# A change to a kernel

A Trainium2 kernel in raw Bass. Each change is traced through the code before it is run; then its result is given, and at the end why.

## The inputs

From the reference program:

~~~python
D_MODEL = 1024
BATCH = 1
SEQ = 512
DEPTH = 1
HEAD_DIM = 64
N_HEADS = 8
N_KV_HEADS = 2
GROUP = N_HEADS // N_KV_HEADS
WINDOW = 128
BLOCK = 128
ATTN_SCALE = HEAD_DIM ** -0.5
ATTN_WIDTH = N_HEADS * HEAD_DIM
KV_WIDTH = N_KV_HEADS * HEAD_DIM
CONV_GROUPS = 8
CONV_WIDTH = CONV_GROUPS * 64
CONV_K = 3
IN_WIDTH = ATTN_WIDTH + 2 * KV_WIDTH + 3 * CONV_WIDTH + 2 * D_MODEL
D_FF = 2816
FFN_CONV_K = 3
NORM_EPS = 1e-5
DEPTH_2 = 2
CHUNK = 64
MIX_WIDTH = D_MODEL
ATT_HEADS = 8
ATT_HEAD_DIM = 64
ATT_WIDTH = ATT_HEADS * ATT_HEAD_DIM
LEFT_CHUNKS = 8
BAND = (LEFT_CHUNKS + 1) * CHUNK
REL_CLIP = 256
RET_HEADS = 4
RET_HEAD_DIM = 128
RET_WIDTH = RET_HEADS * RET_HEAD_DIM
SPLIT_WIDTHS = (ATT_WIDTH, ATT_WIDTH, ATT_WIDTH, ATT_WIDTH,
                RET_WIDTH, RET_WIDTH, RET_WIDTH, RET_WIDTH)
IN_WIDTH_2 = sum(SPLIT_WIDTHS)
EPS = 1e-6
ROPE_BASE = 10000.0
NEG_INF = -1e30
_drawn_inputs = setup_inputs
def setup_inputs(seed=0):
    out = dict(first_inputs(seed))
    for name, value in second_inputs(seed + 1).items():
        if name != "x":
            out[name + "_2"] = value
    return out
def setup_inputs(seed=0):
    import zlib
    import numpy as np
    out = dict(_drawn_inputs(seed))
    spreads = {}
    factors = {'sinks': 7.599, 'ffn_norm': 2.922, 'rel_bias_2': 8.0, 'final_gain_2': 2.867}
    for name, (base, spread) in spreads.items():
        noise = np.random.default_rng([zlib.crc32(name.encode()), seed]).standard_normal(out[name].shape)
        drawn = base * np.exp(spread * noise) if base else spread * noise
        out[name] = __import__('jax').numpy.asarray(drawn.astype(out[name].dtype))
    for name, factor in factors.items():
        out[name] = (out[name] * factor).astype(out[name].dtype)
    return out
~~~

## The kernel

This version passes the check below. Parts that the changes do not touch are left out, as marked.

~~~python
from contextlib import ExitStack
import numpy as np
import concourse.bass as bass
from concourse import mybir
F32 = mybir.dt.float32
F32R = mybir.dt.float32r
I32 = mybir.dt.int32
ALU = mybir.AluOpType
ACT = mybir.ActivationFunctionType
P = 128
SEQ = 512
NB = SEQ // P
D = 1024
KT = D // P
# ... lines 15 to 22 left out
IN1, BRANCH, OUT1, UP, DOWN = 0, 34, 42, 50, 94
# ... lines 24 to 26 left out
IN1_TILES = [0, 1, 2, 3, 4, 5, 6, 7, 10, 11, 14, 15, 8, 9, 12, 13, 16, 17] + list(range(18, 34))
# ... lines 28 to 43 left out
FIRST_UNITS = 4
def main_bank(u):
    if FIRST_UNITS <= u < FIRST_UNITS + 3:
# ... lines 47 to 74 left out
def two_pi_parts(scale):
    rest, parts = 2 * np.pi * scale, []
    for _ in range(5):
# ... lines 78 to 82 left out
def two_blocks_kernel(
    nc, x, mix_norm, w_in, b_in, sinks, conv_w, w_attn_branch, w_conv_branch, w_out, ffn_norm, w_up,
    ffn_conv_w, w_down, final_norm, positions_2, norm_gain_2, w_in_2, w_out_2, rel_bias_2,
    final_gain_2, out,
):
# ... lines 88 to 99 left out
    mean = keep("mean", [P, P], F32)
# ... lines 101 to 103 left out
    raw = keep("raw", [P, 2, 8, 256], F32)
    w_hi = keep("w_hi", [P, 4, 8, P], F32R)
    w_lo = keep("w_lo", [P, 4, 8, P], F32R)
    h = keep("h", [P, KT, SEQ], F32)
    x_hi = keep("x_hi", [P, KT, SEQ], F32R)
    x_lo = keep("x_lo", [P, KT, SEQ], F32R)
# ... lines 110 to 136 left out
    x_rows = at("x_rows", [P, NB, D], F32, 0)
# ... lines 138 to 188 left out
    out_rows = at("out_rows", [P, NB, D], F32, 28)
    gain_row = at("gain_row", [P, D], F32, 76)
    main = [nc.alloc_psum_tensor(f"main{i}", [P, SEQ], F32) for i in range(4)]
    aux = [nc.alloc_psum_tensor(f"aux{i}", [P, SEQ], F32) for i in range(4)]
    all_banks = main + aux
# ... lines 194 to 205 left out
    turned_banks = (aux[2], main[3])
    def spans(steps, blocks):
        at, placed = 0, []
        for t, b in steps:
            width = P * len(blocks(b))
            placed.append((t, b, blocks(b), slice(at, at + width)))
            at += width
        return placed
    rounds1 = [spans(steps, lambda b: list(range(max(b - 1, 0), b + 1))) for steps in ROUNDS1]
    rounds2 = [spans(steps, lambda b: list(range(b + 1))) for steps in ROUNDS2]
    def mixed_tile(tile, steps):
        (t, b), (t_last, b_last) = steps[0], steps[-1]
        if t != t_last:
            return tile[:, t:t_last + 1, b * P:(b + 1) * P]
        return tile[:, t, :].rearrange("p (b s) -> p b s", s=P)[:, b:b_last + 1:max(b_last - b, 1), :]
    def block_of(tile, b):
        return tile[:, b * P:(b + 1) * P]
    def key_rows(head):
        return sum_sq[:, head % 2, 0:STATES * P]
    def states(head):
        return squares[:, head % 2, 0:STATES * P]
    def sem(name):
        return nc.alloc_semaphore(name)
    half_loaded = [sem("half_loaded0"), sem("half_loaded1")]
    half_hi = sem("half_hi")
    half_lo = sem("half_lo")
    x_loaded = [sem(f"x_loaded{i}") for i in range(4)]
    mix_loaded = sem("mix_loaded")
    vec_loaded = sem("vec_loaded")
    raw_loaded = [sem("raw_loaded0"), sem("raw_loaded1")]
    bias_loaded = sem("bias_loaded")
    band_stored = sem("band_stored")
    rel_loaded = sem("rel_loaded")
    const_loaded = sem("const_loaded")
    out_stored = sem("out_stored")
    hi_ready = sem("hi_ready")
# ... lines 242 to 247 stand in the diff
    x_turned = sem("x_turned")
    h_ready = sem("h_ready")
    band_ready = sem("band_ready")
    x_hi_ready = sem("x_hi_ready")
    x_ready = sem("x_ready")
    sq_ready = sem("sq_ready")
    sq_added = sem("sq_added")
    final_added = sem("final_added")
    norm_summed = sem("norm_summed")
    norm_inverted = sem("norm_inverted")
    root_ready = sem("root_ready")
    diagonal_ready = sem("diagonal_ready")
    factor_spread = sem("factor_spread")
    factor_ready = sem("factor_ready")
# ... lines 262 to 330 left out
    class Steps:
# ... lines 332 to 334 left out
        def then(self, instruction):
            self.n += 1
            instruction.then_inc(self.semaphore, 1)
# ... lines 338 to 350 left out
    def tile_rows(w, k0, kn, c0, cn):
        return w[k0 * P:(k0 + kn) * P, c0:c0 + cn].rearrange("(k p) c -> p k c", p=P)
# ... lines 353 to 358 left out
    def raw_unit(u):
        if in_rows(u):
            return raw[:, u // 2 % 2, 4 * (u % 2):4 * (u % 2) + 4, :].rearrange("p r (a c) -> p (r a) c", a=2)
        return raw[:, u // 2 % 2, :, (u % 2) * P:(u % 2 + 1) * P]
    def weight_rows(u, k):
        return [w[:, u % 4, 4 * (k % 2):4 * (k % 2) + 4, :].rearrange("p r c -> p (r c)")
                for w in (w_hi, w_lo)]
# ... lines 366 to 368 left out
    def _(sp):
        def panel(n, first, second):
            if n >= 2:
                sp.wait_ge(lo_ready, 2 * n - 2)
            load(n % 2, first, second)
        def load(slot, first, second):
            sp.dma_start(raw[:, slot, 0:4, :], first).then_inc(raw_loaded[slot], 16)
            sp.dma_start(raw[:, slot, 4:8, :], second).then_inc(raw_loaded[slot], 16)
        def projection(n, w, c0):
            panel(n, tile_rows(w, 0, 4, c0, 256), tile_rows(w, 4, 4, c0, 256))
        def x_chunk(c):
            sp.dma_start(x_rows[:, :, 256 * c:256 * c + 256],
                         x[0, :, 256 * c:256 * c + 256].rearrange("(b p) d -> p b d", p=P))\
                .then_inc(x_loaded[c], 16)
        def small_loads():
            rows = lambda v: v.rearrange("(t p) -> t p", p=P)
            sp.dma_start(vec_rows[C_BIN:C_FFN, :], rows(b_in[0])).then_inc(vec_loaded, 16)
            sp.dma_start(vec_rows[C_FFN:C_FIN, :], rows(ffn_norm[0])).then_inc(vec_loaded, 16)
            sp.dma_start(vec_rows[C_FIN:C_GAIN, :], rows(final_norm)).then_inc(vec_loaded, 16)
            sp.dma_start(vec_rows[C_GAIN:C_FGAIN, :],
                          norm_gain_2.rearrange("l (t p) -> (l t) p", p=P)).then_inc(vec_loaded, 16)
            sp.dma_start(vec_rows[C_FGAIN:C_CONV, :], rows(final_gain_2)).then_inc(vec_loaded, 16)
            sp.dma_start(vec_rows[C_CONV:N_COLS, :],
                          conv_w[0].rearrange("j (t p) -> (j t) p", p=P)).then_inc(vec_loaded, 16)
            sp.dma_start(tap_rows[:], ffn_conv_w[0].rearrange("j (t c) -> (j t) c", c=P)
                          .rearrange("(a p) c -> p a c", a=2)).then_inc(vec_loaded, 16)
            sp.dma_start(sink_cols[:], sinks.to_broadcast((P, 8))).then_inc(vec_loaded, 16)
# ... lines 396 to 405 stand in the diff
        x_chunk(1)
# ... lines 407 to 412 stand in the diff
            projection(i, w_in[0], IN1_TILES[2 * i] * P)
            if i == 6:
                sp.wait_ge(band_ready, 1)
                sp.dma_start(band_rows, band[:]).then_inc(band_stored, 16)
        for i in range(4):
            panel(BRANCH // 2 + i, tile_rows(w_attn_branch[0], 0, 4, 256 * i, 256),
                  tile_rows(w_conv_branch[0], 0, 4, 256 * i, 256))
        for i in range(4):
            projection(OUT1 // 2 + i, w_out[0], 256 * i)
        with sp.Fori(0, FF_PASSES) as i:
            counts = snapped(sp, [4 * i + UP - 2, 4 * i + UP])
            columns = snapped(sp, [256 * i, 256 * i + D_FF])
            for part in range(2):
                halves = [w_up[0][512 * j:512 * j + 512, bass.ds(columns[part], 256)]
                          .rearrange("(k p) c -> p k c", p=P) for j in range(2)]
                sp.wait_ge(lo_ready, counts[part])
                load((UP // 2 + part) % 2, *halves)
        for i in range(11):
            pair = []
            for j in (2 * i, 2 * i + 1):
                half, k = j // 11, 2 * (j % 11)
                rows = tile_rows(w_down[0], k, 2, 512 * half, 512)
                pair.append(rows.rearrange("p k (c n) -> p k c n", c=2))
            n = DOWN // 2 + i
            sp.wait_ge(lo_ready, 2 * n - 2)
            for j in range(2):
                dst = raw[:, n % 2, 4 * j:4 * j + 4, :].rearrange("p (k c) n -> p k (c n)", c=2)
                src = pair[j].rearrange("p k c n -> p k (c n)")
                sp.dma_start(dst, src).then_inc(raw_loaded[n % 2], 16)
        def rows_panel(n, w, pair, column):
            sp.wait_ge(lo_ready, 2 * n - 2)
            for e in range(2):
                sp.dma_start(raw[:, n % 2, 4 * e:4 * e + 4, :].rearrange("p (k r) c -> p k (r c)", k=2),
                             tile_rows(w, 2 * (pair + e), 2, column, 512)).then_inc(raw_loaded[n % 2], 16)
# ... lines 447 to 457 left out
        sp.wait_ge(rotated, 8 * LAYERS)
        sp.dma_start(gain_row[:], final_gain_2.rearrange("(a d) -> a d", a=1).to_broadcast((P, D)))\
            .then_inc(gain_loaded, 16)
        for b in range(NB):
            rows = slice(b * P, (b + 1) * P)
            sp.wait_ge(right_ready, b + 1)
            sp.dma_start(out[0, rows, 512:], out_rows[:, b, 512:]).then_inc(out_stored, 16)
            sp.wait_ge(left_ready, b + 1)
            sp.dma_start(out[0, rows, 0:512], out_rows[:, b, 0:512]).then_inc(out_stored, 16)
        sp.wait_ge(out_stored, 32 * NB)
    @block.tensor
    def _(pe):
        def products(u, bank, rows, right_hi, right_lo, first, last, waits=None):
            for j, r in enumerate(rows):
                if waits:
                    waits(j)
                hi, lo = w_hi[:, u % 4, r, :], w_lo[:, u % 4, r, :]
                pe.matmul(bank, hi, right_hi[j], start=first and j == 0, stop=False)
                pe.matmul(bank, hi, right_lo[j], start=False, stop=False)
                done = pe.matmul(bank, lo, right_hi[j], start=False, stop=last and j == len(rows) - 1)
            return done
        def operands_wait(u):
            pe.wait_ge(lo_ready, u + 1)
            if last_use(u) is not None:
                pe.wait_ge(bank_empty, emptied(last_use(u)))
        def project(u, phase, between=None, hi=x_hi, lo=x_lo, ready=x_ready, wait=False):
            operands_wait(u)
            bank = all_banks[main_bank(u)][:]
            for k in range(KT):
                if wait:
                    pe.wait_ge(ready, KT * phase + k + 1)
                done = products(u, bank, [k], [hi[:, k, :]], [lo[:, k, :]], k == 0, k == KT - 1)
                if k == KT - 1:
                    done.then_inc(unit_done, 1)
                if between:
                    between(k + 1)
        def sum_tokens(column, *squared):
            for b in range(NB):
                for j, tile in enumerate(squared):
                    done = pe.matmul(aux[3][:, column + b:column + b + 1], tile[:, b * P:(b + 1) * P],
                                     mean[:, 0:1], start=j == 0, stop=j == len(squared) - 1)
            return done
        def sum_norm(count, norms=1):
            pe.wait_ge(sq_added, count)
            if norms == 2:
                pe.wait_ge(final_added, KT)
            for which in range(norms):
                done = sum_tokens(NB * which, sum_sq[:, which, :])
            done.then_inc(norm_summed, 1)
# ... lines 507 to 511 left out
        def spread_factor(index):
            pe.wait_ge(diagonal_ready, index + 1)
            if index == 3:
                pe.wait_ge(factor_ready, 3)
            spread_diagonal().then_inc(factor_spread, 1)
# ... lines 517 to 520 left out
        def mix(n, spans, value, turned):
# ... lines 522 to 524 left out
            for step, (t, b, blocks, columns) in enumerate(spans):
                for j, kb in enumerate(blocks):
                    for half in range(2):
                        rows = slice(64 * half, 64 * half + 64)
                        column = columns.start + j * P
                        done = pe.matmul(aux[3][rows, step * P:(step + 1) * P], value(t, kb, half),
# ... lines 531 to 541 left out
        def score(n, spans, queries, keys):
            for t, b, blocks, columns in spans:
                query = queries[:, t, b * P:(b + 1) * P]
                key = keys(t)[:, blocks[0] * P:(blocks[-1] + 1) * P]
                for half in range(2):
                    if n >= 1 and columns.start == 0:
                        pe.wait_ge(peaked, 2 * n - 1 + half)
                    rows = slice(64 * half, 64 * half + 64)
                    done = pe.matmul(aux[half][:, columns], query[rows], key[rows], start=True, stop=True)
                    if columns == spans[-1][3]:
                        done.then_inc(scored, 1)
        def attention_slot(r, first, rounds, queries, keys, value, soft, turned):
            if 2 <= r < len(rounds) + 2:
                turn(first + r - 2, r - 2, rounds[r - 2], soft)
            if r < len(rounds):
# ... lines 557 to 567 stand in the diff
        def turn_x(k):
            pe.wait_ge(x_loaded[k // 2], 16)
            if k == 3:
                pe.wait_ge(cols_ready, 1)
            if k >= 4:
                pe.wait_ge(h_ready, k - 3)
            for b in range(NB):
# ... lines 575 to 596 stand in the diff
        pe.transpose(aux[0][:, 0:N_COLS], vec_rows[:], ident[0:N_COLS, 0:N_COLS])
        for a in range(2):
            done = pe.transpose(aux[0][:, 128 + 66 * a:194 + 66 * a], tap_rows[:, a, :],
                                ident[0:66, 0:66])
        done.then_inc(vec_turned, 1)
        for u, k in ((0, 6), (1, 6), (0, 7), (1, 7), (2, 6), (2, 7), (3, 6), (3, 7)):
            first_products(u, k)
        def slot1(r):
            if r == 0:
                pe.wait_ge(v_ready, 1)
            if r == 2:
                pe.wait_ge(bank_empty, emptied(ATT1 - 1))
            attention_slot(r, 0, rounds1, q1, lambda t: k_twice[:, t // 2, :],
                           lambda t, kb, half: v_rows[:, kb, t // 2, :], soft1, turned1)
        sum_norm(KT)
        pe.wait_ge(cols_ready, 2)
        for u in range(IN1 + FIRST_UNITS, BRANCH):
            def between(k, u=u):
                if k == 4 and u == 5:
                    spread_factor(0)
                if k == 4 and ATT1 <= u < ATT1 + len(ROUNDS1) + 3:
                    slot1(u - ATT1)
            project(u, 0, between)
            if u == 8:
                pe.wait_ge(biased, 6)
                turn_v()
        for u in range(BRANCH, OUT1):
            operands_wait(u)
            if u == BRANCH:
                pe.wait_ge(attn_ready, 4)
                pe.wait_ge(conv_ready, 4)
                pe.wait_ge(mixed_read, len(ROUNDS1))
            products(u, main[u % 4][:], range(4), [attn_hi[:, k, :] for k in range(4)],
                     [attn_lo[:, k, :] for k in range(4)], True, True)
            products(u, aux[u % 4][:], range(4, 8), [conv_hi[:, k, :] for k in range(4)],
                     [conv_lo[:, k, :] for k in range(4)], True, True).then_inc(unit_done, 1)
# ... lines 633 to 643 stand in the diff
            for part in range(4):
                u = UP + part
                pe.wait_ge(lo_ready, weights[part])
                pe.wait_ge(bank_empty, banks[part])
                products(u, main[u % 4][:], range(KT), [x_hi[:, k, :] for k in range(KT)],
                         [x_lo[:, k, :] for k in range(KT)], True, True).then_inc(unit_done, 1)
        for u in range(DOWN, IN2):
            panel, c = divmod(u - DOWN, 2)
            pe.wait_ge(lo_ready, u + 1)
            for j in (2 * panel, 2 * panel + 1):
                half, k = j // 11, 2 * (j % 11)
                if half == 1 and k == 0 and c == 0:
                    pe.wait_ge(bank_empty, emptied(DOWN - 1))
                pe.wait_ge(g_ready, k + 2)
                for ch in range(2):
                    bank = (main if half else aux)[2 * c + ch][:]
                    done = products(u, bank, [4 * (j % 2) + ch, 4 * (j % 2) + 2 + ch],
# ... lines 661 to 669 left out
        for layer in range(LAYERS):
# ... lines 671 to 740 left out
            def value_products(u, b, k):
                bank = main[b][:]
                hi, lo = weight_rows(u, k)
                x, rest = [t[:, k, b * P:(b + 1) * P] for t in (x_hi, x_lo)]
                pe.matmul(bank, x, hi, start=k == 0, stop=False)
                pe.matmul(bank, rest, hi, start=False, stop=False)
                return pe.matmul(bank, x, lo, start=False, stop=k == KT - 1)
            for i in range(VALUE_UNITS):
                u, pair = u0 + i, (2 * (i % 4), 2 * (i % 4) + 1)
                pe.wait_ge(lo_ready, u + 1)
                whole = i % 4 in (0, 3)
                for k in pair:
                    if i < 4:
                        pe.wait_ge(x_ready, KT * (2 + layer) + (k + 1 if layer else 4 if k < 4 else 8))
# ... lines 755 to 757 left out
                if whole:
                    for b in range(NB):
                        if i % 4 == 0:
                            pe.wait_ge(bank_empty, emptied(u - 4 + b))
                        for k in pair:
# ... lines 763 to 766 left out
                if i == 1:
                    sum_norm((3 + layer) * KT, 2 - layer)
                if i == 3:
                    spread_factor(2 + 2 * layer)
                if i == 5 and layer == 0:
                    spread_factor(3)
                if layer == LAYERS - 1 and i >= TURN_H:
                    turn_h(i - TURN_H)
            for i in range(VALUE_UNITS, 32):
                u = u0 + i
                def between(k, i=i):
                    if 8 * i + k in ATT2_SLOTS:
                        slot2(ATT2_SLOTS.index(8 * i + k))
                    if k % 4 == 0 and 2 * i + k // 4 - 1 >= 43:
                        ret_slot(2 * i + k // 4 - 1 - 43)
                project(u, 2 + layer, between)
                if layer == LAYERS - 1 and TURN_H <= i < TURN_H + KT:
                    turn_h(i - TURN_H)
            if layer < LAYERS - 1:
                for u in (u0 + 32, u0 + 33):
                    operands_wait(u)
                    for k in range(KT - 1):
                        if u == u0 + 32:
                            pe.wait_ge(y_ready, KT * layer + k + 1)
                        products(u, main[u % 4][:], [k], [y_hi[:, k, :]], [y_lo[:, k, :]], k == 0, False)
# ... lines 792 to 794 left out
                for u in (u0 + 32, u0 + 33):
                    products(u, main[u % 4][:], [KT - 1], [y_hi[:, KT - 1, :]], [y_lo[:, KT - 1, :]],
                             False, True).then_inc(unit_done, 1)
                for i in range(2, 8):
                    project(u0 + 32 + i, layer, hi=y_hi, lo=y_lo)
        def row_products(v, b, k):
            u, bank = ROWS + v, (main if v < 4 else aux)[b][:]
            hi, lo = weight_rows(u, k)
            y, rest = [t[:, k, b * P:(b + 1) * P] for t in (y_hi, y_lo)]
            pe.matmul(bank, y, hi, start=k == 0, stop=False)
            pe.matmul(bank, rest, hi, start=False, stop=False)
            return pe.matmul(bank, y, lo, start=False, stop=k == KT - 1)
        for v in range(6):
            pe.wait_ge(lo_ready, ROWS + v + 1)
# ... lines 809 to 818 left out
        pe.wait_ge(lo_ready, UNITS)
# ... lines 820 to 824 left out
    def _(act):
        steps = Steps(act, scalar_step)
# ... lines 827 to 830 left out
        act.wait_ge(ident_ready, 1)
        preload(ACT.Copy)
        def split(u, loaded=None, done=None):
# ... lines 834 to 836 left out
            act.wait_ge(raw_loaded[n % 2], 32 * (n // 2 + 1) - 16 if loaded is None else loaded)
            if u >= 4:
                act.wait_ge(unit_done, u - 3 if done is None else done)
            act.activation(w_hi[:, u % 4, :, :], raw_unit(u), ACT.Copy).then_inc(hi_ready, 1)
        def input_tile(n, k, gain):
            act.activation(x_hi[:, k, :], h[:, k, :], ACT.Copy, scale=gain).then_inc(x_hi_ready, 1)
# ... lines 843 to 857 left out
        def spread(index, target):
            act.wait_ge(factor_spread, index + 1)
            act.activation(target, aux[3][:], ACT.Copy).then_inc(factor_ready, 1)
        def exps(n, r, spans, soft, sinks=False):
            for half in range(2):
                act.wait_ge(peak_ready, 2 * n + half + 1)
                for step, (t, b, blocks, columns) in enumerate(spans):
                    which = (slice(None), n % 2, half, slice(step, step + 1))
# ... lines 866 to 868 left out
                    block = soft(r, half)[:, columns]
                    done = act.activation(block, block, ACT.Exp, bias=neg_peak[which],
                                          accum_out=total[which])
                done.then_inc(exp_ready, 1)
        def copy_turned(n, spans, turned):
            if n >= 2:
                act.wait_ge(mixed, n - 1)
            width = spans[-1][3].stop
            for half in range(2):
                act.wait_ge(probs_turned, 2 * n + half + 1)
                done = act.activation(turned[:, half, 0:width], turned_banks[half][:, 0:width], ACT.Copy)
            done.then_inc(turned_ready, 1)
        def attention_slot(r, first, rounds, soft, turned, sinks):
            if 2 <= r < len(rounds) + 2:
# ... lines 883 to 893 stand in the diff
                .then_inc(x_hi_ready, 1)
        def square_x(k):
            act.wait_ge(h_ready, k + 1)
# ... lines 897 to 912 stand in the diff
        act.wait_ge(cols_ready, 2)
        split(4)
        split(5)
        norm_root(0, 1)
        split(6)
        split(7)
        spread(0, factor[:])
        def slot1(r):
            attention_slot(r, 0, rounds1, soft1, turned1, True)
        def attn_round(t):
            act.wait_ge(mixed_read, 2 * t + 2)
            act.activation(attn_hi[:, t, :], q1[:, t, :], ACT.Copy).then_inc(attn_hi_ready, 1)
        for u in range(IN1, BRANCH):
            tile = IN1_TILES[u]
# ... lines 927 to 929 left out
            if u >= FIRST_UNITS:
                split(u + 4)
            bias = cols[:, C_BIN + tile:C_BIN + tile + 1]
            if u < 6:
                act.wait_ge(bank_empty, u + 1)
                row = q1[:, u, :] if u < 4 else k_raw[:] if u == 4 else v_raw[:]
                if u == 4:
                    steps.then(act.activation(row, row, ACT.Identity, bias=bias))
                    steps.settle()
                    for g in range(2):
                        for half in range(2):
                            done = act.activation(k_twice[64 * half:64 * half + 64, g, :],
                                                  k_raw[64 * g:64 * g + 64, :], ACT.Copy)
# ... lines 943 to 945 left out
            if u == 9:
                act.wait_ge(v_turned, 1)
                turned_v = aux[3][:].rearrange("p (b g d) -> p b g d", b=NB, g=2)
                act.activation(v_rows[:], turned_v, ACT.Copy).then_inc(v_ready, 1)
# ... lines 950 to 953 left out
            if u in (11, 12, 17, 18):
                t = (11, 12, 17, 18).index(u)
                act.wait_ge(conv_made, t + 1)
                act.activation(conv_hi[:, t, :], conv_f[:], ACT.Copy).then_inc(conv_hi_ready, 1)
# ... lines 958 to 967 left out
        for u in range(BRANCH, OUT1):
# ... lines 969 to 974 left out
            act.activation(merged_hi[:, m, :], gates[:, m, :], ACT.Copy).then_inc(merged_hi_ready, 1)
        for u in range(OUT1, UP):
# ... lines 977 to 986 left out
        def finish_value(part, k, count):
            act.wait_ge(g_made, count)
            act.activation(g_hi[:, bass.ds(k, 1), :].rearrange("p k s -> p (k s)"), val_y[:, part, :],
                           ACT.Copy).then_inc(g_hi_ready, 1)
        def feed_forward(i, first):
            units = snapped(act, [4 * i + UP + j for j in range(5)])
            panels = snapped(act, [32 * i + 32 * ((UP + 4 + 2 * j) // 4 + 1) - 16 for j in range(2)])
# ... lines 994 to 998 left out
            steps.then(act.activation(last_taps[:], pass_taps(slice(2, 3), i), ACT.Copy))
            for part in range(4):
                u = UP + part
# ... lines 1002 to 1010 left out
                act.activation((gate_y if part < 2 else val_y)[:, part % 2, :],
                               up_in[:, part % 2, 2:SEQ + 2], ACT.Copy,
# ... lines 1013 to 1028 left out
        for u in range(DOWN, IN2):
# ... lines 1030 to 1037 left out
            if panel in (5, 10):
                n0 = (0 if panel == 5 else 4) + 2 * c
                for n in (n0, n0 + 1):
                    k = DOWN_ORDER[n]
                    act.wait_ge(bank_empty, DOWN + n + 1)
                    act.activation(x_hi[:, k, :], h[:, k, :], ACT.Copy, scale=gg[:, k:k + 1])\
                        .then_inc(x_hi_ready, 1)
# ... lines 1045 to 1048 left out
        for layer in range(LAYERS):
# ... lines 1050 to 1052 left out
            def ret_slot(r, layer=layer):
                head, phase = divmod(r, 4)
                n = 4 * layer + head
                if phase >= 1 and head < RET_HEADS:
                    act.wait_ge(ret_state_made, STATES * n + phase)
                    act.activation(block_of(states(head), phase - 1), aux[1][:, 0:P], ACT.Copy)\
# ... lines 1059 to 1069 left out
                if phase == 0 and head >= 2:
                    act.wait_ge(ret_turned, n - 1)
                    act.activation(rq[:, head - 2, :], aux[3][:], ACT.Copy).then_inc(ret_normed, 1)
# ... lines 1073 to 1086 left out
            for i in range(32):
                u = u0 + i
                if i == 3:
                    act.wait_ge(root_ready, 3 + layer)
                    for b in range(NB):
# ... lines 1092 to 1095 left out
                        act.activation(v2[:, b, :], main[b][:], ACT.Copy,
                                       scale=r_tok[:, 1 - layer, b:b + 1]).then_inc(bank_empty, 1)
                slot(2 * i)
                if 17 <= i < 25:
# ... lines 1100 to 1103 left out
                    act.activation(swapped(n)[0:64, :], straight(n)[64:128, :], ACT.Copy)
                    act.activation(swapped(n)[64:128, :], straight(n)[0:64, :], ACT.Copy)\
                        .then_inc(swap_ready, 1)
                slot(2 * i + 1)
                if layer == LAYERS - 1 and TURN_H <= i < TURN_H + KT:
                    k = i - TURN_H
                    act.wait_ge(h_turned, k + 1)
                    act.activation(h[:, k, :], aux[k % 2][:], ACT.Copy).then_inc(h_copied, 1)
# ... lines 1112 to 1127 left out
                if i >= 25:
                    t = i - 25
                    act.wait_ge(y_made, 8 * layer + t + 1)
                    act.activation(y_hi[:, t, :], gate2[:, (u - 1) % 4, :], ACT.Copy)\
                        .then_inc(y_hi_ready, 1)
            act.wait_ge(y_made, 8 * layer + 8)
            act.activation(y_hi[:, 7, :], gate2[:, (u0 + 31) % 4, :], ACT.Copy).then_inc(y_hi_ready, 1)
# ... lines 1135 to 1149 left out
        for b in range(NB):
            act.wait_ge(left_added, b + 1)
            steps.settle()
            steps.then(square_rows(0, b))
        for b in range(NB):
# ... lines 1155 to 1164 left out
            act.activation(out_rows[:, b, 0:512], out_rows[:, b, 0:512], ACT.Copy,
                           scale=r_tok[:, 0, b:b + 1]).then_inc(left_ready, 1)
    @block.vector
    def _(dve):
        steps = Steps(dve, vector_step)
        def split(u, rounded=None, done=None):
# ... lines 1171 to 1173 left out
            dve.wait_ge(hi_ready, u + 1 if rounded is None else rounded)
            if u >= 4:
                dve.wait_ge(unit_done, u - 3 if done is None else done)
            dve.tensor_tensor(w_lo[:, u % 4, :, :], raw_unit(u),
                              w_hi[:, u % 4, :, :].bitcast(F32), ALU.subtract).then_inc(lo_ready, 1)
        def input_rest(n, k, gain):
            dve.wait_ge(x_hi_ready, n + 1)
            dve.scalar_tensor_tensor(x_lo[:, k, :], h[:, k, :], gain, x_hi[:, k, :].bitcast(F32),
                                     ALU.mult, ALU.subtract).then_inc(x_ready, 1)
        def invert_norm(index, eps, two=False):
            dve.wait_ge(norm_summed, index + 1)
            steps.then(dve.tensor_scalar(r_tok[:, 0, :], aux[3][:, 0:NB], eps, None, ALU.add))
            steps.settle()
            if two:
                steps.then(dve.scalar_tensor_tensor(r_tok[:, 1, :], r_tok[:, 0, :], EPS2,
                                                    aux[3][:, NB:2 * NB], ALU.mult, ALU.add))
                steps.settle()
            norms = slice(0, 2 if two else 1)
            dve.reciprocal(r_tok[:, norms, :], r_tok[:, norms, :]).then_inc(norm_inverted, 1)
        def make_diagonal(which, ready=diagonal_ready):
            for b in range(NB):
                steps.then(dve.tensor_scalar(diag_hi[:, b, :], ident[:], r_tok[:, which, b:b + 1], None,
# ... lines 1196 to 1207 left out
        def soften(n, r, spans, table, scale, start, soft):
# ... lines 1209 to 1217 left out
            for half in range(2):
                dve.wait_ge(peaked, 2 * n + half + 1)
                steps_of = slice(0, len(spans))
# ... lines 1221 to 1224 left out
            mixed_rows = aux[3][:, 0:P * target.shape[1]].rearrange("p (e s) -> p e s", s=P)
            dve.tensor_copy(target, mixed_rows).then_inc(mixed_read, 1)
        def normalise(n, r, spans, soft, with_sink):
            for half in range(2):
                dve.wait_ge(exp_ready, 2 * n + half + 1)
            which = (slice(None), n % 2, slice(None), slice(0, len(spans)))
            if with_sink:
                steps.then(dve.tensor_tensor(total[which], total[which], sink_exp[which], ALU.add))
                steps.settle()
            steps.then(dve.reciprocal(share[which], total[which]))
            steps.settle()
            for half in range(2):
                for step, (t, b, blocks, columns) in enumerate(spans):
                    block = soft(r, half)[:, columns]
                    done = dve.tensor_scalar(block, block, share[:, n % 2, half, step:step + 1], None, ALU.mult)
# ... lines 1240 to 1251 stand in the diff
                                     x_hi[:, k, :].bitcast(F32), ALU.mult, ALU.subtract)\
                .then_inc(x_ready, 1)
        def keep_x(k):
# ... lines 1255 to 1273 stand in the diff
        steps.settle()
        dve.tensor_tensor(gg[:], cols[:, C_FIN:C_FIN + KT], cols[:, C_GAIN:C_GAIN + KT], ALU.mult)\
            .then_inc(cols_ready, 1)
        split(4)
        split(5)
        invert_norm(0, EPS1)
        dve.wait_ge(root_ready, 1)
        make_diagonal(0)
        split(6)
        split(7)
        dve.wait_ge(bias_loaded, 16)
        dve.tensor_copy(band[:, 0:383], bias_rows[:, 129:512])
        dve.tensor_copy(band[:, 383:BAND], bias_rows[:, 512:513].to_broadcast((16, 256)))
        dve.memset(band[:, BAND:BAND + 1], 0.0).then_inc(band_ready, 1)
# ... lines 1288 to 1299 left out
        def convolve(t, slot):
# ... lines 1301 to 1306 left out
            else:
                dve.wait_ge(ident_ready, 2)
            steps.then(dve.scalar_tensor_tensor(conv_in[:, 2:], cc[:, slot, :], bias_c, cx[:, slot, :],
                                                ALU.add, ALU.mult))
            steps.settle()
            steps.then(dve.tensor_scalar(conv_f[:], conv_in[:, 2:], tap(2), None, ALU.mult))
            for j in (1, 0):
                steps.settle()
                steps.then(dve.scalar_tensor_tensor(conv_f[:], conv_in[:, j:SEQ + j], tap(j), conv_f[:],
# ... lines 1316 to 1324 left out
        for u in range(IN1, BRANCH):
# ... lines 1326 to 1332 left out
            if u >= FIRST_UNITS:
# ... lines 1334 to 1345 left out
        for u in range(BRANCH, OUT1):
# ... lines 1347 to 1349 left out
            steps.then(dve.tensor_tensor(gates[:, m, :], main[u % 4][:], gates[:, m, :], ALU.mult))
# ... lines 1351 to 1362 left out
        for u in range(OUT1, UP):
# ... lines 1364 to 1366 left out
            add_residual(u, m, main[u % 4][:])
            if m >= 1:
                input_rest(KT + m - 1, m - 1, cols[:, C_FFN + m - 1:C_FFN + m])
        dve.wait_ge(bank_empty, UP)
# ... lines 1371 to 1374 left out
        def convolve_ff(part, bank, tile, pair):
# ... lines 1376 to 1379 left out
            steps.then(dve.scalar_tensor_tensor(target, up_in[:, part % 2, 1:SEQ + 1], tap(1), target,
# ... lines 1381 to 1384 left out
            if part >= 2:
                dve.wait_ge(up_made, tile)
                dve.wait_ge(silu_ready, pair)
# ... lines 1388 to 1394 left out
        def feed_forward(i, first):
            units = snapped(dve, [4 * i + UP + j for j in range(9)])
# ... lines 1397 to 1400 left out
            for part in range(4):
                u = UP + part
                dve.wait_ge(unit_done, units[part + 1])
                if first and part == 0:
                    split(u + 4)
                    dve.wait_ge(factor_ready, 2)
                    dve.wait_ge(ident_ready, 3)
# ... lines 1408 to 1414 left out
                if part == 0:
                    if not first:
                        dve.wait_ge(up_made, tiles[1])
                    steps.then(dve.tensor_copy(early_taps[:], pass_taps(slice(0, 2), i)))
# ... lines 1419 to 1425 left out
        convolve_ff(3, DOWN, DOWN - UP, FT)
        gated_rest(2, FT - 2, FT - 1)
        gated_rest(3, FT - 1, FT)
        def take_turns(coarse):
            steps.settle()
            steps.then(dve.tensor_scalar(turns_f[:], angle[:], 1.0 / (2 * np.pi * coarse), None, ALU.mult))
            steps.settle()
            steps.then(dve.tensor_copy(turns_i[:], turns_f[:]))
            steps.settle()
            steps.then(dve.tensor_copy(turns_f[:], turns_i[:]))
            for part in two_pi_parts(coarse):
                steps.settle()
                steps.then(dve.scalar_tensor_tensor(angle[:], turns_f[:], -part, angle[:],
                                                    ALU.mult, ALU.add))
        def rotary_step(step):
            if step == 0:
                dve.wait_ge(pos_loaded, 16)
                dve.wait_ge(const_loaded, 16)
                steps.then(dve.tensor_copy(angle[:], turns_i[:]))
                steps.settle()
                steps.then(dve.tensor_scalar(angle[:], angle[:], consts[:, 0:1], None, ALU.mult))
            elif step < 4:
                take_turns((2.0 ** 18, 2.0 ** 9, 1.0)[step - 1])
            else:
                steps.settle()
                steps.then(dve.tensor_scalar(angle[:], angle[:], float(np.float32(3.1415925)),
# ... lines 1452 to 1455 left out
                steps.then(dve.tensor_scalar(turns_f[:], angle[:], -1.0, None, ALU.mult))
                steps.settle()
                steps.then(dve.tensor_tensor(turns_f[:], turns_f[:], angle[:], ALU.max))
# ... lines 1459 to 1470 left out
        for u in range(DOWN, IN2):
# ... lines 1472 to 1477 left out
            if panel in (5, 10):
                for ch in range(2):
                    n = (0 if panel == 5 else 4) + 2 * c + ch
                    add_residual(u, DOWN_ORDER[n], (aux if panel == 5 else main)[2 * c + ch][:])
# ... lines 1482 to 1494 left out
        for layer in range(LAYERS):
# ... lines 1496 to 1508 left out
            def ret_slot(r, layer=layer):
# ... lines 1510 to 1527 left out
                if phase == 1 and head >= 1:
                    dve.wait_ge(ret_squared, n)
                    steps.then(dve.tensor_scalar(r_tok[:, 0, :], r_tok[:, 0, :], 1.0 / RET_DIM, EPS2,
# ... lines 1531 to 1562 left out
            for i in range(32):
# ... lines 1564 to 1568 left out
                if i == 7:
                    for b in range(NB):
# ... lines 1571 to 1574 left out
                        dve.tensor_scalar(rv[:, b, :], main[b][:], r_tok[:, 1 - layer, b:b + 1], None,
                                          ALU.mult).then_inc(bank_empty, 1)
                dve.wait_ge(unit_done, u + 1)
                if i < VALUE_UNITS:
                    pass
# ... lines 1580 to 1607 left out
                if layer == 0 and 6 <= i < 14:
                    k = i - 6
                    if k == 0:
                        dve.wait_ge(factor_ready, 4)
                        dve.wait_ge(x_ready, 3 * KT)
# ... lines 1613 to 1623 left out
            if layer < LAYERS - 1:
                for i in range(8):
# ... lines 1626 to 1628 left out
                    add_residual(u, i, main[u % 4][:])
# ... lines 1630 to 1633 left out
        def add_rows(half, b):
            bank = (aux if half else main)[b][:].rearrange("p (k c) -> p k c", c=P)
# ... lines 1636 to 1644 left out
            add_rows(0, b).then_inc(left_added, 1)
            dve.wait_ge(left_added, b + 1)
            dve.tensor_tensor(wide(out_rows[:, b, 0:512]), h_rows(0, b), wide(gain_row[:, 0:512]), ALU.mult)\
                .then_inc(left_gained, 1)
        for b in range(NB):
            dve.wait_ge(rows_done, b + 1)
            add_rows(1, b).then_inc(right_added, 1)
            dve.wait_ge(right_squared, b + 1)
            steps.then(dve.scalar_tensor_tensor(r_tok[:, 0, b:b + 1], row_sums[:, 0, b:b + 1], EPS2,
                                                row_sums[:, 1, b:b + 1], ALU.add, ALU.add))
            steps.settle()
            dve.reciprocal(r_tok[:, 0, b:b + 1], r_tok[:, 0, b:b + 1]).then_inc(row_inverted, 1)
            dve.wait_ge(row_root, b + 1)
            dve.scalar_tensor_tensor(wide(out_rows[:, b, 512:]), h_rows(1, b), r_tok[:, 0, b:b + 1],
                                     wide(gain_row[:, 512:]), ALU.mult, ALU.mult).then_inc(right_ready, 1)
# ... lines 1660 to 1667 stand in the diff
        pool.affine_select(out=ident[:], in_=ident[:], compare_op=ALU.not_equal, fill=1.0, base=0,
                           pattern=[[-1, P]], channel_multiplier=1).then_inc(ident_ready, 1)
        steps.then(pool.affine_select(out=window[:], in_=window[:], compare_op=ALU.is_gt, fill=MASKED,
                                      base=0, pattern=[[1, 256]], channel_multiplier=-1))
        steps.settle()
        steps.then(pool.affine_select(out=window[:], in_=window[:], compare_op=ALU.is_ge, fill=MASKED,
                                      base=P, pattern=[[-1, 256]], channel_multiplier=1))
        steps.settle()
        pool.memset(conv_in[:, 0:2], 0.0).then_inc(ident_ready, 1)
        def gather(n0, norms_read):
            for k in range(KT):
                tile = squares[:, k % 2, :]
                pool.wait_ge(sq_ready, n0 + k + 1)
                if k == 0:
                    if norms_read:
# ... lines 1683 to 1691 left out
        pool.wait_ge(unit_done, UP)
        pool.memset(up_in[:, :, 0:2], 0.0).then_inc(ident_ready, 1)
        gather(2 * KT, 2)
        for layer in range(LAYERS):
            pool.wait_ge(rel_loaded, 16 * (layer + 1))
            pool.memset(rel[0:64, :, 0:64], MASKED).then_inc(masked, 1)
            for n in range(8 * layer, 8 * layer + 8):
# ... lines 1699 to 1701 left out
                steps.then(pool.tensor_tensor(swapped(n), swapped(n), sin_t[:], ALU.mult))
# ... lines 1703 to 1710 left out
_INS = ["x", "mix_norm", "w_in", "b_in", "sinks", "conv_w", "w_attn_branch", "w_conv_branch", "w_out",
# ... lines 1712 to 1732 left out
~~~

## The check

Each version is built for the chip and then run in the instruction-level simulator with its race detector on. The run must end, and the outputs must be finite and agree with the reference within bounds. A version can fail by a data race, a semaphore race, a deadlock, NaN or inf, wrong values, a read of memory that it has not written, or a refusal by the build. The simulator fills memory that was never written with NaN and refuses most reads of bytes that still belong to an earlier tile.

## Change 1, to the kernel above

~~~diff
--- before.py
+++ after.py
@@ -242,6 +242,7 @@
     lo_ready = sem("lo_ready")
     unit_done = sem("unit_done")
     bank_empty = sem("bank_empty")
+    mean_ready = sem("mean_ready")
     ident_ready = sem("ident_ready")
     vec_turned = sem("vec_turned")
     cols_ready = sem("cols_ready")
@@ -396,10 +397,12 @@
             sp.dma_start(bias_rows[:], rel_bias_2.rearrange("l h r -> (l h) r")).then_inc(bias_loaded, 16)
             sp.dma_start(consts[:], constants[:, RET_HEADS * SEQ:])\
                 .then_inc(const_loaded, 16)
-        def first_panel(i, half):
-            rows = tile_rows(w_in[0], 4 * half, 4, IN1_TILES[2 * i] * P, 256)
-            sp.dma_start(raw[:, i, 4 * half:4 * half + 4, :], rows)\
-                .then_inc(raw_loaded[i] if half else half_loaded[i], 16)
+        FIRST_PIECES = ((0, 2), (2, 2), (4, 4))
+        def first_panel(i, piece):
+            k, n = FIRST_PIECES[piece]
+            rows = tile_rows(w_in[0], k, n, IN1_TILES[2 * i] * P, 256)
+            sp.dma_start(raw[:, i, k:k + n, :], rows)\
+                .then_inc(half_loaded[i] if piece < 2 else raw_loaded[i], 16)
         x_chunk(0)
         first_panel(0, 0)
         first_panel(1, 0)
@@ -407,6 +410,8 @@
         first_panel(0, 1)
         first_panel(1, 1)
         x_chunk(2)
+        first_panel(0, 2)
+        first_panel(1, 2)
         x_chunk(3)
         small_loads()
         for i in range(2, 17):
@@ -557,11 +562,13 @@
                 score(first + r, rounds[r], queries, keys)
             if 3 <= r < len(rounds) + 3:
                 mix(first + r - 3, rounds[r - 3], value, turned(r - 3))
-        pe.wait_ge(ident_ready, 1)
+        pe.wait_ge(mean_ready, 1)
         def warm_up(times):
             for _ in range(times):
                 pe.transpose(main[3][:, 0:P], ident[:], ident[:])
-        warm_up(3)
+        for _ in range(5):
+            pe.matmul(main[3][:, 0:P], mean[:], mean[:], start=True, stop=True)
+        pe.wait_ge(ident_ready, 1)
         pe.wait_ge(mix_loaded, 16)
         pe.transpose(aux[3][:, 0:KT], vec_rows[0:KT, :], ident[0:KT, 0:KT]).then_inc(vec_turned, 1)
         warm_up(5)
@@ -575,22 +582,38 @@
                 done = pe.transpose(aux[k % 4][:, b * P:(b + 1) * P], x_rows[:, b, k * P:(k + 1) * P],
                                     ident[:])
             done.then_inc(x_turned, 1)
+        def first_step(u):
+            hi, lo = w_hi[:, u % 4, 0, :], w_lo[:, u % 4, 0, :]
+            pe.wait_ge(x_hi_ready, 1)
+            pe.wait_ge(half_hi, u + 1)
+            pe.matmul(main[u][:], hi, x_hi[:, 0, :], start=True, stop=False)
+            yield
+            pe.wait_ge(x_ready, 1)
+            pe.matmul(main[u][:], hi, x_lo[:, 0, :], start=False, stop=False)
+            yield
+            pe.wait_ge(half_lo, u + 1)
+            pe.matmul(main[u][:], lo, x_hi[:, 0, :], start=False, stop=False)
+            yield
         def first_products(u, k):
             pe.wait_ge(x_ready, k + 1)
-            if k == 0:
-                pe.wait_ge(half_lo, u + 1)
+            if k == 2:
+                pe.wait_ge(half_lo, FIRST_UNITS + u + 1)
             if k == 4:
                 pe.wait_ge(lo_ready, u + 1)
-            done = products(u, main[u][:], [k], [x_hi[:, k, :]], [x_lo[:, k, :]], k == 0, k == KT - 1)
+            done = products(u, main[u][:], [k], [x_hi[:, k, :]], [x_lo[:, k, :]], False, k == KT - 1)
             if k == KT - 1:
                 done.then_inc(unit_done, 1)
         turn_x(0)
         turn_x(1)
-        warm_up(12)
-        for k in range(KT - 2):
+        warm_up(7)
+        for pair in ((0, 1), (2, 3)):
+            for _ in zip(*[first_step(u) for u in pair]):
+                pass
+        turn_x(2)
+        for k in range(1, KT - 2):
             for u in range(FIRST_UNITS):
                 first_products(u, k)
-                if u == (3 if k == 0 else 1):
+                if u == 1:
                     turn_x(k + 2)
         pe.wait_ge(vec_loaded, 16 * 8)
         pe.wait_ge(h_ready, 5)
@@ -633,11 +656,12 @@
         for u in range(OUT1, UP):
             project(u, 0, hi=merged_hi, lo=merged_lo, ready=merged_ready, wait=u == OUT1)
         for u in range(UP, UP + 4):
-            project(u, 1, wait=u == UP)
-            if u == UP:
-                sum_norm(2 * KT)
-            if u == UP + 1:
-                spread_factor(1)
+            def between(k, u=u):
+                if k == 2 and u == UP + 1:
+                    sum_norm(2 * KT)
+                if k == 2 and u == UP + 2:
+                    spread_factor(1)
+            project(u, 1, between, wait=u == UP)
         with pe.Fori(1, FF_PASSES) as i:
             weights = snapped(pe, [4 * i + UP + part + 1 for part in range(4)])
             banks = snapped(pe, [4 * i + UP + part - 3 for part in range(4)])
@@ -883,11 +907,11 @@
                 copy_turned(first + r - 2, rounds[r - 2], turned(r - 2))
             if r < len(rounds):
                 exps(first + r, r, rounds[r], soft, sinks)
-        def split_half(u, half):
-            act.wait_ge(raw_loaded[u // 2] if half else half_loaded[u // 2], 16)
-            rows = slice(4 * half, 4 * half + 4)
+        def split_piece(u, piece):
+            act.wait_ge(raw_loaded[u // 2] if piece == 2 else half_loaded[u // 2], 16 if piece != 1 else 32)
+            rows = (slice(0, 2), slice(2, 4), slice(4, 8))[piece]
             act.activation(w_hi[:, u, rows, :], raw[:, u // 2, rows, (u % 2) * P:(u % 2 + 1) * P],
-                           ACT.Copy).then_inc(hi_ready if half else half_hi, 1)
+                           ACT.Copy).then_inc(hi_ready if piece == 2 else half_hi, 1)
         def round_x(k):
             act.wait_ge(x_turned, k + 1)
             act.activation(x_hi[:, k, :], aux[k % 4][:], ACT.Copy, scale=cols[:, C_MIX + k:C_MIX + k + 1])\
@@ -897,16 +921,18 @@
             square(k, k)
         act.wait_ge(cols_ready, 1)
         round_x(0)
-        split_half(0, 0)
-        split_half(1, 0)
+        split_piece(0, 0)
+        split_piece(1, 0)
         round_x(1)
-        split_half(2, 0)
-        split_half(3, 0)
+        split_piece(2, 0)
+        split_piece(3, 0)
+        for u in range(FIRST_UNITS):
+            split_piece(u, 1)
         for k in range(2, KT):
             round_x(k)
-            if k in (2, 3):
-                split_half(2 * k - 4, 1)
-                split_half(2 * k - 3, 1)
+            if k in (3, 4):
+                split_piece(2 * k - 6, 2)
+                split_piece(2 * k - 5, 2)
             square_x(k - 2)
         square_x(KT - 2)
         square_x(KT - 1)
@@ -1240,12 +1266,12 @@
                 done.then_inc(probs_ready, 1)
         dve.wait_ge(vec_turned, 1)
         dve.tensor_copy(cols[:, C_MIX:C_MIX + KT], aux[3][:, 0:KT]).then_inc(cols_ready, 1)
-        def split_half(u, half):
-            dve.wait_ge(hi_ready if half else half_hi, u + 1)
-            rows = slice(4 * half, 4 * half + 4)
+        def split_piece(u, piece):
+            dve.wait_ge(hi_ready if piece == 2 else half_hi, u + 1 + FIRST_UNITS * (piece == 1))
+            rows = (slice(0, 2), slice(2, 4), slice(4, 8))[piece]
             dve.tensor_tensor(w_lo[:, u, rows, :], raw[:, u // 2, rows, (u % 2) * P:(u % 2 + 1) * P],
                               w_hi[:, u, rows, :].bitcast(F32), ALU.subtract)\
-                .then_inc(lo_ready if half else half_lo, 1)
+                .then_inc(lo_ready if piece == 2 else half_lo, 1)
         def rest_x(k):
             dve.wait_ge(x_hi_ready, k + 1)
             dve.scalar_tensor_tensor(x_lo[:, k, :], aux[k % 4][:], cols[:, C_MIX + k:C_MIX + k + 1],
@@ -1255,19 +1281,21 @@
             dve.tensor_copy(h[:, k, :], aux[k % 4][:]).then_inc(h_ready, 1)
         dve.wait_ge(cols_ready, 1)
         rest_x(0)
-        split_half(0, 0)
-        split_half(1, 0)
-        split_half(2, 0)
-        split_half(3, 0)
+        for u in range(FIRST_UNITS):
+            split_piece(u, 0)
         rest_x(1)
+        for u in range(FIRST_UNITS):
+            split_piece(u, 1)
         keep_x(0)
+        rest_x(2)
         keep_x(1)
-        for k in range(2, KT):
+        for k in range(3, KT):
             rest_x(k)
-            keep_x(k)
-            if k in (2, 3):
-                split_half(2 * k - 4, 1)
-                split_half(2 * k - 3, 1)
+            keep_x(k - 1)
+            if k in (3, 4):
+                split_piece(2 * k - 6, 2)
+                split_piece(2 * k - 5, 2)
+        keep_x(KT - 1)
         dve.wait_ge(vec_turned, 2)
         steps.then(dve.tensor_copy(cols[:, KT:], aux[0][:, KT:N_COLS]))
         steps.then(dve.tensor_copy(taps[:], aux[0][:, 128:260]))
@@ -1660,8 +1688,8 @@
     @block.gpsimd
     def _(pool):
         steps = Steps(pool, pool_step)
+        pool.memset(mean[:], 1.0 / D).then_inc(mean_ready, 1)
         steps.then(pool.memset(ident[:], 0.0))
-        steps.then(pool.memset(mean[:], 1.0 / D))
         steps.then(pool.memset(ones[:].bitcast(F32), 1.0))
         steps.then(pool.memset(window[:], 0.0))
         steps.settle()
~~~

### Trace

1. Hunks, in order.
- New semaphore `mean_ready`.
- SP: the first two panels load in pieces of rows 0-1, 2-3 and 4-7. Pieces 0 and 1 increment `half_loaded[i]`, piece 2 `raw_loaded[i]`. Piece 2 is issued after `x_chunk(2)`.
- PE warm-up: five matmuls of `mean` into `main[3]` before `ident_ready`.
- PE first products: k=0 goes through the `first_step` generators; `half_lo` counts go up to 8; `turn_x(2)` moves.
- PE, UP units: `sum_norm(2 * KT)` and `spread_factor(1)` move inside `between` of UP+1 and UP+2.
- ACT: `split_piece` replaces `split_half`, with `half_loaded` waits of 16 and 32 and a new order.
- DVE: `split_piece`, and `keep_x` lags `rest_x` by one.
- Pool: the memset of `mean` goes first and increments `mean_ready`.

2. `mean`. Pool runs `pool.memset(mean[:], 1.0 / D).then_inc(mean_ready, 1)`, and PE waits for `mean_ready` 1 before its first matmul. The increment is on the writing instruction. The operands are F32 [128,128] in SBUF and the output is 128 columns of one PSUM bank, which is legal. Later PE readers in `sum_tokens` follow that wait on the same queue. The memset no longer counts in `steps`, and `Steps.n` counts itself. Closed.

3. `main[3]` in the warm-up. Matmuls, then transposes, write it with no reader. `first_step(3)` opens the bank with `start=True`. The Trainium skill's PSUM page says such a matmul clears the bank's bits and overwrites, and matmuls complete in program order. Closed.

4. PE's k=0 products. `zip` for units 0 and 1 issues hi·x_hi twice, hi·x_lo twice, then lo·x_hi twice. Each unit has its own bank, `main[u]`. The waits are `x_hi_ready` 1, `half_hi` u+1, `x_ready` 1 and `half_lo` u+1. ACT produces `half_hi` 1-4 as piece 0 of units 0-3, and 5-8 as piece 1, on one in-order queue. The other pair does the same on `main[2]` and `main[3]`. Later products pass `first=False`, so k=1 to 7 accumulate. The order is right.

5. Are the weight rows ready for k=1, 2 and 4? k=1 uses row 1, in piece 0, covered by `half_lo` u+1. k=2 waits for `half_lo` 4+u+1: 5 for unit 0, 8 for unit 3. DVE issues its four piece-1 splits after its four piece-0 splits, and its own waits are `half_hi` 5-8. k=3 follows k=2. k=4 waits for `lo_ready` u+1, from piece 2. Closed.

6. Can the turn order deadlock or overwrite aux? `turn_x(0)`, `(1)` and `(2)` go first. At k=1, `turn_x(3)` waits for `cols_ready` 1. At k=2, `turn_x(4)` reuses `aux[0]` and waits for `h_ready` 1, from `keep_x(0)`. DVE runs `rest_x(0)`, pieces 0, `rest_x(1)`, pieces 1, `keep_x(0)`, `rest_x(2)`, `keep_x(1)`, then `rest_x(3)`, `keep_x(2)`. `rest_x(0)` waited for `x_hi_ready` 1, so ACT's read of `aux[0]` is over as well. At k=5, `turn_x(7)` needs `h_ready` 4, from `keep_x(3)` in DVE trip k=4. That trip needs `x_hi_ready` 5, which needs `x_turned` 5, and this was made at PE's k=2. ACT's `square_x(k-2)` needs `h_ready` k-1; at k=4 that is 3, from `keep_x(2)` in DVE trip 3, before `rest_x(4)`. No cycle.

7. Piece-2 splits. ACT at k=3 splits units 0 and 1, at k=4 units 2 and 3. DVE at k=3 waits for `hi_ready` 1 and 2. PE needs `lo_ready` only at k=4. SP's panel 2 waits for `lo_ready` 2, and by then DVE has issued and completed pieces 0 and 1 of units 0 and 1 ahead on its queue, with ACT's reads before them. Slot 0 of `raw` may be refilled. `raw_loaded[0]` still receives 16 from the first panel, so the later count 48 for n=2 holds.

8. Loads of pieces 0 and 1. SP issues, with no wait printed between them: `x_chunk(0)`, `first_panel(0, 0)`, `first_panel(1, 0)`, `x_chunk(1)`, `first_panel(0, 1)`, `first_panel(1, 1)`. Pieces 0 and 1 of panel 0 both run `.then_inc(half_loaded[i] if piece < 2 else raw_loaded[i], 16)` on `half_loaded[0]`. ACT's piece 0 waits `half_loaded[u // 2]` >= 16 and then reads rows 0-1. Does 16 mean that piece 0 has landed? The semaphore's total is 32. The Trainium skill's DMA page says up to 16 engines each post their own +1, that completion is not FIFO per issuing engine, and that with two DMAs in flight on one semaphore the wait can pass before the first has landed. For example, 12 increments from piece 0 and 4 from piece 1 make 16 while four engines' shares of rows 0-1 are missing.

9. Does anything hold piece 1 back until ACT's wait at 16 has passed? SP waits on nothing before `first_panel(0, 1)`; its first printed waits on split progress are in `panel`, for n >= 2. `x_chunk(1)` in between is only another DMA and orders nothing. So the wait at 16 can be met by either piece's increments. The same holds for `half_loaded[1]`. The wait at 32 for piece 1 is sound, being the total.

10. Is this new? Before, `half_loaded[i]` had one DMA of 16 and `raw_loaded[i]` another, and the four x chunks have four semaphores. `vec_loaded` is awaited at 16 * 8, its full total, and the later `raw_loaded` wait of 48 is a full total too. The intermediate wait at 16 with 32 in flight has no counterpart in these lines.

11. UP units. `sum_norm` at k=2 of UP+1 writes `aux[3]`, while `products` writes that unit's own main bank. DVE at part 0 waits for `factor_ready` 2, which needs PE in UP+2 at k=2. PE reaches it with `lo_ready` UP+3, from a split issued for an earlier unit, and with its bank emptied by unit UP-2. No cycle shows in printed lines; ACT's lines 1002 to 1010 are left out.

12. Weighing. The arithmetic, bank reuse and queue orders close. The shared `half_loaded[i]` with an intermediate wait does not: its increments come from two unordered DMAs on every schedule, so a detector of semaphore races should report it at the first wait of 16. The possible early read of `raw` rows 0-1 is its consequence and ranks second. The forecast is a semaphore race on `half_loaded`.

Verdict before the run: it fails with a semaphore race (chance of passing: 8 in 100).

### Result

The version failed with a semaphore race.

~~~text
SemaphoreRace: Activation (I-5917) waits for semaphore $100 half_loaded0 >= 16, which can be met by SP (I-135) (incremented it to 16) and also by SP (I-138) (incremented it to 32): on hardware the wait may pass after either.
~~~

## Trying a fix

Steps 8 and 9 found it: I-135 and I-138 are the piece 0 and piece 1 loads of panel 0, reaching 16 and 32 on `half_loaded0`, and I-5917 is ACT's wait at 16. Piece 1 needs its own semaphore, for panel 1 as well, keeping both loads in flight.

~~~diff
--- before.py
+++ after.py
@@ -228,4 +228,5 @@
         return nc.alloc_semaphore(name)
     half_loaded = [sem("half_loaded0"), sem("half_loaded1")]
+    second_loaded = [sem("second_loaded0"), sem("second_loaded1")]
     half_hi = sem("half_hi")
     half_lo = sem("half_lo")
@@ -403,5 +404,5 @@
             rows = tile_rows(w_in[0], k, n, IN1_TILES[2 * i] * P, 256)
             sp.dma_start(raw[:, i, k:k + n, :], rows)\
-                .then_inc(half_loaded[i] if piece < 2 else raw_loaded[i], 16)
+                .then_inc((half_loaded, second_loaded, raw_loaded)[piece][i], 16)
         x_chunk(0)
         first_panel(0, 0)
@@ -909,5 +910,5 @@
                 exps(first + r, r, rounds[r], soft, sinks)
         def split_piece(u, piece):
-            act.wait_ge(raw_loaded[u // 2] if piece == 2 else half_loaded[u // 2], 16 if piece != 1 else 32)
+            act.wait_ge((half_loaded, second_loaded, raw_loaded)[piece][u // 2], 16)
             rows = (slice(0, 2), slice(2, 4), slice(4, 8))[piece]
             act.activation(w_hi[:, u, rows, :], raw[:, u // 2, rows, (u % 2) * P:(u % 2 + 1) * P],
~~~

Each first-panel piece now has one DMA of 16 behind its wait of 16, for both panels. Later increments of `raw_loaded` start only after `lo_ready` 2 or 4, behind ACT's waits on piece 2, and its counts are unchanged. Two more semaphores are allocated; the total is not printed but likely stays within the 256 on the core, of which some are reserved. The remaining risk is a hidden fault in the reordered turns or in the UP units, whose printed orders close, so passing is likely. Chance of passing: 88 in 100.

The patched version passed the check.

The pass confirms that the race on `half_loaded` is gone for both panels, and that no other fault shows behind it; the patched version was not run on a chip. The patch cures the fault: each wait of 16 is now its semaphore's whole count up to that point. It adds no wait and keeps all three pieces in flight, at the price of two semaphores. The reordered turns and the moved UP calls passed only together with the rest.

## Why change 1 failed

The deciding rule is in the message ("the wait may pass after either") and in the Trainium skill's DMA page: a DMA's increment arrives as separate +1 writes, so two DMAs in flight on one semaphore can fill each other's count. By that page ACT could, on a chip, round rows 0-1 of `raw` before all of them had landed; that was not run. Before change 1, each `half_loaded[i]` had a single DMA.

The trace in hindsight. The forecast before the run was right. Steps 8 and 9 decided it, and they hold: two DMAs on `half_loaded[0]`, a wait at 16 under a total of 32, and no SP wait between the issues.

The 12 + 4 split in step 8 is a valid example of 16 increments from two DMAs. Step 11 rested partly on left-out lines (`main_bank`, `last_use`, ACT's UP part). The patched version keeps the new orders of steps 4 to 7 and 11, so its pass settles those doubts for the checker; it settles nothing about the chip.

To carry over. When a load is split into more DMAs on an existing semaphore, check each wait below the new total: unless the later DMA is ordered after that wait, or after the increments that the wait counts, either DMA's increments can meet it.
